# Conditioned convolution and squared-ReLU MLP layer with final normalisation

A Trainium2 kernel in raw Bass, and a series of changes to it. Each change is traced through the code, then its result is given.

The kernel keeps the residual stream in `xb` as 16 chunks of 512 columns and streams 176 weight units through `raw`, `whi` and `wlo`; ScalarE makes the high float32r part, GpSimd and later VectorE the low part, and PE adds three products per tile in `ps`. VectorE runs a GLU and a 31-tap causal convolution on each chunk in place in `xb`, while ScalarE squares the convolved chunks and GpSimd sums them for a layer norm. The MLP then runs in eight blocks: eight hidden units, followed by eight `w2_unit` calls whose two-bank results VectorE adds into `xb` with `x2`. Conditioning rows pass through `adar` and end as columns of `modb`. Each engine has its own instruction stream, ordered against the others, and against itself where needed, by semaphores that count finished instructions, such as `conv_done`, `x2_done`, `unit_done` and `wlo_done`.

## The inputs

The reference program's inputs, by name, type and shape:

~~~text
x: float32 [1, 512, 2048]
c: float32 [1, 2048]
ada_w: float32 [1, 2048, 12288]
ada_b: float32 [1, 12288]
norm1_g: float32 [1, 2048]
norm2_g: float32 [1, 2048]
mlp_w1: float32 [1, 2048, 8192]
mlp_w2: float32 [1, 8192, 2048]
final_g: float32 [2048]
conv_w_in: float32 [1, 2048, 4096]
conv_b_in: float32 [1, 4096]
conv_w_dw: float32 [1, 31, 2048]
conv_b_dw: float32 [1, 2048]
conv_ln_g: float32 [1, 2048]
conv_ln_b: float32 [1, 2048]
conv_w_out: float32 [1, 2048, 2048]
conv_b_out: float32 [1, 2048]
nsa_w_q: float32 [0, 2048, 2048]
nsa_w_kv_cmp: float32 [0, 2048, 1024]
nsa_w_kv_slc: float32 [0, 2048, 1024]
nsa_w_kv_win: float32 [0, 2048, 1024]
nsa_cmp_pe: float32 [0, 2, 32, 128]
nsa_cmp_w1: float32 [0, 2, 32, 128, 128]
nsa_cmp_w2: float32 [0, 2, 128, 128]
nsa_w_gate: float32 [0, 2048, 48]
nsa_b_gate: float32 [0, 48]
nsa_w_o: float32 [0, 2048, 2048]
pool_w: float32 [0, 4, 512, 512]
pool_b: float32 [0, 2048]
pool_scale: float32 [0, 2048]
mla_w_dq: float32 [0, 2048, 512]
mla_q_norm_g: float32 [0, 512]
mla_w_uq: float32 [0, 512, 3072]
mla_w_dkv: float32 [0, 2048, 320]
mla_kv_norm_g: float32 [0, 256]
mla_w_uk: float32 [0, 256, 2048]
mla_w_uv: float32 [0, 256, 2048]
mla_w_o: float32 [0, 2048, 2048]
~~~

## The kernel

This version passes the check below.

~~~python
from contextlib import ExitStack
import numpy as np
import concourse.bass as bass
from concourse import mybir
F32 = mybir.dt.float32
F32R = mybir.dt.float32r
ALU = mybir.AluOpType
ACT = mybir.ActivationFunctionType
ET = mybir.EngineType
P = 128
D = 2048
T = 512
KC = D // P
FF = 4 * D
BLK = 8
NBLK = FF // P // BLK
TAPS = 31
EPS = 1e-6
TILES = 16
U = TILES * P
RAW = 4
WS = 2
A0, A1, B0, B1, C0, W2_0 = 0, 8, 32, 40, 48, 56
NUNITS = C0 + 2 * BLK * NBLK
LO_POOL = B0 + 2
M_G1, M_SC2, M_SH2, M_G2 = 2 * KC, 3 * KC, 4 * KC, 5 * KC
ADA = 6 * KC
ADA_A1, ADA_B0, ADA_B1, ADA_C0 = 24, 12, 16, 12
SMALL_G1 = 2 * KC + 4
PARAMS = [("ada_b", ADA), ("norm1_g", KC), ("norm2_g", KC), ("final_g", KC), ("b_in", 2 * KC), ("b_dw", KC),
          ("ln_g", KC), ("ln_b", KC), ("b_out", KC), ("w_dw", KC * TAPS)]
COL, _n = {}, 0
for _name, _w in PARAMS:
    COL[_name] = _n
    _n += _w
NPAR = _n
def trunk_kernel(nc, xT, c, w, ada, par, out):
    x_d = xT.rearrange("(k p) t -> p k t", p=P)
    out_d = out.rearrange("(k p) t -> p k t", p=P)
    with ExitStack() as ctx:
        def sb(name, shape, dt=F32, scope=ctx):
            return scope.enter_context(nc.sbuf_tensor(name, shape, dt))
        def sem(name):
            return ctx.enter_context(nc.semaphore(name))
        xb = sb("xb", [P, KC * T])
        hhi = sb("hhi", [P, KC * T], F32R)
        hlo = sb("hlo", [P, KC * T], F32R)
        raw = sb("raw", [P, RAW, U])
        whi = sb("whi", [P, WS, U], F32R)
        wlo = sb("wlo", [P, WS, U], F32R)
        pr = sb("pr", [P, NPAR])
        mod = sb("mod", [P, ADA])
        modb = sb("modb", [P, ADA])
        b1p = sb("b1p", [P, 2 * KC])
        g1b = sb("g1b", [P, KC])
        rstd = sb("rstd", [P, T])
        ta = sb("ta", [P, T])
        tb = sb("tb", [P, T])
        sq = sb("sq", [P, T])
        ssum = sb("ssum", [P, T])
        ones = sb("ones", [P, P])
        with ExitStack() as early:
            csb = sb("csb", [P, D], scope=early)
            adar = sb("adar", [P, 2, D], scope=early)
            sig = sb("sig", [P, T], scope=early)
            acc1 = sb("acc1", [P, T], scope=early)
            s1 = sb("s1", [P, T], scope=early)
            s2 = sb("s2", [P, T], scope=early)
        dhi = sb("dhi", [P, BLK * T], F32R)
        dlo = sb("dlo", [P, BLK * T], F32R)
        ps = ctx.enter_context(nc.psum_tensor("ps", [P, 8, T], F32))
        mu = ssum
        def f(ap):
            return ap.bitcast(F32)
        def ch(buf, k, lo=0, n=T):
            return buf[:, bass.ds(k * T + lo, n)]
        def col(name, k, n=1):
            return pr[:, bass.ds(COL[name] + k, n)]
        x_in = [sem(f"x_in{i}") for i in range(4)]
        xr_in = [sem(f"xr_in{i}") for i in range(4)]
        c_in, par_in = sem("c_in"), sem("par_in")
        raw_in = [sem(f"raw_in{i}") for i in range(RAW)]
        ada_in = [sem(f"ada_in{i}") for i in range(2)]
        out_done = sem("out_done")
        ones_set = sem("ones_set")
        cs_ready = sem("cs_ready")
        whi_done = sem("whi_done")
        wlo_done = sem("wlo_done")
        unit_done = sem("unit_done")
        ada_mul = sem("ada_mul")
        ada_used = sem("ada_used")
        small = sem("small")
        xsq_done = sem("xsq_done")
        xsq_used = sem("xsq_used")
        stat_done = sem("stat_done")
        var_done = sem("var_done")
        rstd_done = sem("rstd_done")
        dv = sem("dv")
        ac = sem("ac")
        hf_ready = sem("hf_ready")
        hhi_done = sem("hhi_done")
        hlo_done = sem("hlo_done")
        sig_done = sem("sig_done")
        glu_done = sem("glu_done")
        conv_done = sem("conv_done")
        csq_done = sem("csq_done")
        s1_done = sem("s1_done")
        s2_done = sem("s2_done")
        yg_done = sem("yg_done")
        x1_done = sem("x1_done")
        x1sq_done = sem("x1sq_done")
        ss1_done = sem("ss1_done")
        relu_done = sem("relu_done")
        dsq_done = sem("dsq_done")
        dhi_done = sem("dhi_done")
        dlo_done = sem("dlo_done")
        x2_done = sem("x2_done")
        x2sq_done = sem("x2sq_done")
        ss2_done = sem("ss2_done")
        fin_done = sem("fin_done")
        block = ctx.enter_context(nc.Block())
        def loop(eng, n0, n1):
            return nc.Fori(n0, n1, engines=(eng,))
        def wait_raw(eng, q, off=0):
            eng.wait_ge(raw_in[q % RAW], 16 * (q // RAW + 1) + (16 // RAW) * off)
        def wait_ada(eng, a, off=0):
            eng.wait_ge(ada_in[a % 2], 16 * (a // 2 + 1) + 8 * off)
        @block.sync
        def _(sp):
            sp.dma_start(csb[:], c.partition_broadcast(P)).then_inc(c_in, 16)
            sp.dma_start(pr[:], par).then_inc(par_in, 16)
            for i in range(4):
                sp.dma_start(xb[:, 4 * i * T:4 * (i + 1) * T].rearrange("p (k t) -> p k t", t=T),
                             x_d[:, 4 * i:4 * i + 4, :]).then_inc(x_in[i], 16)
            def load_unit(q, off=0):
                if q >= RAW:
                    sp.wait_ge(wlo_done, q - RAW + 1 + off)
                sp.dma_start(raw[:, q % RAW:q % RAW + 1, :], w[:, bass.ds(q + off, 1), :]
                             ).then_inc(raw_in[q % RAW], 16)
            def load_ada(a, off=0):
                if a >= 2:
                    sp.wait_ge(ada_used, a - 1 + off)
                sp.dma_start(adar[:, a % 2:a % 2 + 1, :], ada[:, bass.ds(a + off, 1), :]
                             ).then_inc(ada_in[a % 2], 16)
            a = 0
            for q in range(A0, A1):
                for _ in range(4):
                    load_ada(a)
                    a += 1
                load_unit(q)
            load_unit(A1)
            load_unit(A1 + 1)
            with loop(ET.SP, 0, 6) as i:
                for s in (0, 2):
                    load_unit(A1 + 2 + s, 4 * i)
                    load_unit(A1 + 3 + s, 4 * i)
                    load_ada(2 * KC + s, 4 * i)
                    load_ada(2 * KC + s + 1, 4 * i)
            a += ADA_A1
            for j in range(8):
                load_unit(B0 + 2 + j)
                for _ in range(3 if j % 2 else 0):
                    load_ada(a)
                    a += 1
                if j % 2 == 0 and j:
                    g = j // 2 - 1
                    sp.wait_ge(hf_ready, KC + 4 * g + 4)
                    sp.dma_start(xb[:, 4 * g * T:4 * (g + 1) * T].rearrange("p (k t) -> p k t", t=T),
                                 x_d[:, 4 * g:4 * g + 4, :]).then_inc(xr_in[g], 16)
            g = 3
            sp.wait_ge(hf_ready, KC + 4 * g + 4)
            sp.dma_start(xb[:, 4 * g * T:4 * (g + 1) * T].rearrange("p (k t) -> p k t", t=T),
                         x_d[:, 4 * g:4 * g + 4, :]).then_inc(xr_in[g], 16)
            for j in range(8):
                load_unit(B1 + 2 + j)
                for _ in range(2):
                    load_ada(a)
                    a += 1
            for j in range(8):
                load_unit(C0 + 2 + j)
                for _ in range(2 if j < 6 else 0):
                    load_ada(a)
                    a += 1
            assert a == ADA
            load_unit(W2_0 + 2)
            load_unit(W2_0 + 3)
            with loop(ET.SP, 1, (NUNITS - W2_0) // RAW) as i:
                for q in range(RAW):
                    load_unit(W2_0 + q, 4 * i)
            for n in range(0, KC, 2):
                sp.wait_ge(fin_done, n + 2)
                sp.dma_start(out_d[:, n:n + 2, :], xb[:, n * T:(n + 2) * T].rearrange("p (k t) -> p k t", t=T)
                             ).then_inc(out_done, 16)
            sp.wait_ge(out_done, 16 * (KC // 2))
        @block.tensor
        def _(pe):
            def product(bank, slot, tile, xhi, xlo, first, last):
                t = slice(tile * P, (tile + 1) * P)
                out = ps[:, bank, :]
                pe.matmul(out, whi[:, slot, t], xhi, start=first, stop=False, skip_group_check=True)
                pe.matmul(out, whi[:, slot, t], xlo, start=False, stop=False, skip_group_check=True)
                return pe.matmul(out, wlo[:, slot, t], xhi, start=False, stop=last, skip_group_check=True)
            def outer_unit(q, s, h0, i=None):
                i, first = (0, s == 0) if i is None else (i, False)
                pe.wait_ge(wlo_done, 2 * i + (q + s + 1))
                for kk in range(2):
                    k = 4 * i + (2 * s + kk)
                    pe.wait_ge(hlo_done, k + (h0 + 1))
                    for o in range(8):
                        last = product(o, s, 8 * kk + o, ch(hhi, k), ch(hlo, k), first and kk == 0, False)
                last.then_inc(unit_done, 1)
            def outer_units(q, h0):
                for s in range(2):
                    outer_unit(q, s, h0)
                with loop(ET.PE, 1, 4) as i:
                    for s in range(2):
                        outer_unit(q, s, h0, i)
            def inner_unit(slot, bank, seen):
                pe.wait_ge(wlo_done, seen)
                for k in range(KC):
                    last = product(bank, slot, k, ch(hhi, k), ch(hlo, k), k == 0, k == KC - 1)
                last.then_inc(unit_done, 1)
            pe.wait_ge(ones_set, 1)
            for k in range(KC):
                pe.wait_ge(xsq_done, k + 1)
                s = pe.matmul(ps[:, 7, :], ones[:], (sq if k % 2 else sig)[:], start=k == 0, stop=k == KC - 1)
                s.then_inc(xsq_used, 1)
            pe.wait_ge(rstd_done, 1)
            outer_units(A0, 0)
            with loop(ET.PE, 0, 6) as i:
                for s in range(2):
                    pe.wait_ge(glu_done, 2 * i + (3 + s))
                    inner_unit(0, 2 * s, 4 * i + (A1 + 2 * s + 1))
                    inner_unit(1, 2 * s + 1, 4 * i + (A1 + 2 * s + 2))
            pe.wait_ge(s1_done, KC + 1)
            pe.matmul(ps[:, 6, :], ones[:], s1[:], start=True, stop=True).then_inc(stat_done, 1)
            pe.wait_ge(s2_done, KC + 1)
            pe.matmul(ps[:, 7, :], ones[:], s2[:], start=True, stop=True).then_inc(stat_done, 1)
            outer_units(B0, KC)
            for s in range(2):
                pe.wait_ge(yg_done, s + 1)
                inner_unit(s, s, B1 + s + 1)
            with loop(ET.PE, 1, 4) as i:
                for s in range(2):
                    pe.wait_ge(yg_done, 2 * i + (7 + s))
                    inner_unit(s, s, 2 * i + (B1 + s + 1))
            pe.wait_ge(ss1_done, KC)
            pe.matmul(ps[:, 2, :], ones[:], ssum[:], start=True, stop=True).then_inc(stat_done, 1)
            outer_units(C0, 2 * KC)
            def w2_unit(m, seen, wait_hidden=None):
                pe.wait_ge(wlo_done, seen)
                for nn in range(2):
                    for k in range(BLK):
                        if wait_hidden is not None and nn == 0:
                            pe.wait_ge(dlo_done, wait_hidden + (k + 1))
                        last = product(4 + 2 * (m % 2) + nn, m % 2, 8 * nn + k, ch(dhi, k), ch(dlo, k),
                                       k == 0, k == BLK - 1)
                last.then_inc(unit_done, 1)
            def w2_block(b):
                pe.wait_ge(x2_done, 16 * b + 1)
                pe.wait_ge(relu_done, 8 * b + 6)
                w2_unit(0, 16 * b + (W2_0 + 1), 8 * b)
                w2_unit(1, 16 * b + (W2_0 + 2))
                with loop(ET.PE, 1, 4) as i:
                    for s in range(2):
                        pe.wait_ge(x2_done, 16 * b + 4 * i + (2 * s - 1))
                        w2_unit(s, 16 * b + 2 * i + (W2_0 + s + 1))
            with loop(ET.PE, 0, NBLK - 1) as b:
                w2_block(b)
                with loop(ET.PE, 0, 4) as i:
                    for s in range(2):
                        pe.wait_ge(relu_done, 8 * b + 2 * i + (BLK + s - 1))
                        inner_unit(s, s, 16 * b + 2 * i + (W2_0 + BLK + s + 1))
            w2_block(NBLK - 1)
            pe.wait_ge(ss2_done, KC)
            pe.matmul(ps[:, 2, :], ones[:], ssum[:], start=True, stop=True).then_inc(stat_done, 1)
        @block.scalar
        def _(act):
            def split_hi(q, off=0):
                wait_raw(act, q, off)
                if q >= WS:
                    act.wait_ge(unit_done, q - WS + 1 + off)
                act.activation(whi[:, q % WS, :], raw[:, q % RAW, :], ACT.Copy).then_inc(whi_done, 1)
            def root(n):
                act.wait_ge(var_done, n)
                act.activation(rstd[:], ta[:], ACT.Sqrt).then_inc(rstd_done, 1)
            def h_hi(k, n):
                act.wait_ge(hf_ready, n + 1)
                act.activation(ch(hhi, k), tb[:], ACT.Copy).then_inc(hhi_done, 1)
            act.wait_ge(c_in, 16)
            act.activation(csb[:], csb[:], ACT.Silu).then_inc(cs_ready, 1)
            for k in range(KC):
                act.wait_ge(x_in[k // 4], 16)
                if k >= 2:
                    act.wait_ge(xsq_used, k - 1)
                act.activation((sq if k % 2 else sig)[:], ch(xb, k), ACT.Square).then_inc(xsq_done, 1)
            root(1)
            for j in range(8):
                h_hi(2 * j, 2 * j)
                split_hi(j)
                h_hi(2 * j + 1, 2 * j + 1)
            act.wait_ge(par_in, 16)
            def sigmoid(c, bank, n):
                act.wait_ge(glu_done, n)
                act.activation(sig[:], ps[:, bank, :], ACT.Sigmoid, bias=col("b_in", c + KC)).then_inc(sig_done, 1)
            def c_square(c):
                act.wait_ge(conv_done, c + 2)
                act.wait_ge(s2_done, c + 1)
                act.activation(sq[:], ch(xb, c), ACT.Square).then_inc(csq_done, 1)
            split_hi(8)
            act.wait_ge(unit_done, A1)
            for c in range(4):
                sigmoid(c, 2 * c + 1, c)
                if c == 0:
                    split_hi(9)
            def ada_sum(a, off):
                act.wait_ge(ada_mul, a - 2 * KC + 1 + off)
                act.activation(adar[:, a % 2, :], adar[:, a % 2, :], ACT.Copy,
                               accum_out=mod[:, bass.ds(a + off, 1)]).then_inc(ada_used, 1)
            with loop(ET.Activation, 0, 6) as i:
                for s in range(2):
                    split_hi(A1 + 2 + 2 * s, 4 * i)
                    split_hi(A1 + 3 + 2 * s, 4 * i)
                    act.wait_ge(unit_done, 4 * i + (A1 + 2 * s + 2))
                    sigmoid(2 * i + (4 + s), 2 * s + 1, 2 * i + (4 + s))
                    ada_sum(2 * KC + 2 * s, 4 * i)
                    ada_sum(2 * KC + 2 * s + 1, 4 * i)
                    c_square(2 * i + s)
            for c in range(12, KC):
                c_square(c)
            root(2)
            def z(k):
                act.wait_ge(hf_ready, KC + k + 1)
                act.wait_ge(hlo_done, KC + k)
                act.activation(sq[:], tb[:], ACT.Silu, scale=col("ln_g", k), bias=col("ln_b", k)).then_inc(ac, 1)
                act.wait_ge(ac, k + 1)
                act.activation(ch(hhi, k), sq[:], ACT.Copy).then_inc(hhi_done, 1)
            for k in range(4):
                z(k)
            for j in range(7):
                split_hi(B0 + 2 + j)
                for k in (4 + 2 * j, 5 + 2 * j):
                    if k < KC:
                        z(k)
            def gated(n, bank):
                if n:
                    act.wait_ge(x1_done, n)
                act.activation(sig[:], ps[:, bank, :], ACT.Identity, scale=modb[:, M_G1 + n:M_G1 + n + 1],
                               bias=g1b[:, n:n + 1]).then_inc(yg_done, 1)
            def x1_square(n):
                act.wait_ge(x1_done, n + 1)
                if n:
                    act.wait_ge(ss1_done, n)
                act.activation(sq[:], ch(xb, n), ACT.Square).then_inc(x1sq_done, 1)
            act.wait_ge(small, SMALL_G1)
            act.wait_ge(unit_done, B1)
            gated(0, 0)
            gated(1, 1)
            split_hi(B1 + 1)
            for n in range(2, 8):
                gated(n, n)
                x1_square(n - 2)
            x1_square(6)
            for j in range(8):
                n = 8 + j
                act.wait_ge(unit_done, B1 + j + 1)
                gated(n, j % 2)
                split_hi(B1 + j + 2)
                x1_square(n - 1)
            x1_square(15)
            root(3)
            for k in range(4):
                h_hi(k, 2 * KC + k)
            for j in range(7):
                split_hi(C0 + 2 + j)
                for k in (4 + 2 * j, 5 + 2 * j):
                    if k < KC:
                        h_hi(k, 2 * KC + k)
            def hidden(j, bank, off=0):
                n = j + off
                if j:
                    act.wait_ge(dlo_done, n)
                act.activation(ta[:], ps[:, bank, :], ACT.Relu).then_inc(relu_done, 1)
                act.wait_ge(relu_done, n + 1)
                act.activation(sq[:], ta[:], ACT.Square).then_inc(dsq_done, 1)
                act.wait_ge(dsq_done, n + 1)
                act.activation(ch(dhi, j % BLK), sq[:], ACT.Copy).then_inc(dhi_done, 1)
            act.wait_ge(ada_used, ADA)
            act.wait_ge(unit_done, W2_0)
            hidden(0, 0)
            split_hi(W2_0 + 1)
            for j in range(1, BLK):
                hidden(j, j)
            with loop(ET.Activation, 0, NBLK - 1) as b:
                for m in range(BLK):
                    split_hi(W2_0 + m + 2, 16 * b)
                for j in range(BLK):
                    act.wait_ge(unit_done, 16 * b + (W2_0 + BLK + j + 1))
                    hidden(BLK + j, j % 2, 8 * b)
                    split_hi(W2_0 + BLK + j + 2, 16 * b)
            q = W2_0 + 16 * (NBLK - 1)
            for m in range(BLK):
                if m < BLK - 2:
                    split_hi(q + m + 2)
                for n in (2 * m, 2 * m + 1):
                    act.wait_ge(x2_done, 16 * (NBLK - 1) + n + 2)
                    if n:
                        act.wait_ge(ss2_done, n)
                    act.activation(sq[:], ch(xb, n), ACT.Square).then_inc(x2sq_done, 1)
            root(4)
        @block.vector
        def _(dve):
            steps = [0]
            def chain(ins):
                steps[0] += 1
                ins.then_inc(dv, 1)
                dve.wait_ge(dv, steps[0])
            dve.memset(ones[:], 1.0).then_inc(ones_set, 1)
            dve.memset(acc1[:, 0:1], 0.0).then_inc(conv_done, 1)
            dve.wait_ge(par_in, 16)
            dve.tensor_scalar(b1p[:, 0:KC], pr[:, COL["ada_b"]:COL["ada_b"] + 2 * KC:2], 1.0, None, ALU.add
                              ).then_inc(small, 1)
            dve.tensor_scalar(b1p[:, KC:2 * KC], col("ada_b", M_SC2, KC), 1.0, None, ALU.add).then_inc(small, 1)
            def variance(bank):
                chain(dve.tensor_scalar(tb[:], ps[:, bank, :], 1.0 / D, EPS, ALU.mult, ALU.add))
                dve.reciprocal(ta[:], tb[:]).then_inc(var_done, 1)
            dve.wait_ge(xsq_used, KC)
            variance(7)
            dve.wait_ge(cs_ready, 1)
            def ada_reduce(a, off=0):
                wait_ada(dve, a, off)
                s = adar[:, a % 2, :]
                dve.scalar_tensor_tensor(s, s, 1.0, csb[:], ALU.mult, ALU.mult,
                                         accum_out=mod[:, bass.ds(a + off, 1)]).then_inc(ada_used, 1)
            def lo_part(k, n, src):
                dve.wait_ge(hhi_done, n + 1)
                dve.tensor_tensor(ch(hlo, k), src[:], f(ch(hhi, k)), ALU.subtract).then_inc(hlo_done, 1)
            def a0_chunk(k):
                first = isinstance(k, int)
                ada_reduce(0, 2 * k)
                if not first:
                    lo_part(k - 1, k - 1, tb)
                ada_reduce(1, 2 * k)
                if first:
                    dve.wait_ge(rstd_done, 1)
                dve.tensor_tensor(ta[:], ch(xb, k), rstd[:], ALU.mult).then_inc(dv, 1)
                dve.wait_ge(ada_used, 2 * k + 2)
                dve.wait_ge(small, 2 * k + 2)
                dve.scalar_tensor_tensor(modb[:, bass.ds(2 * k, 1)], mod[:, bass.ds(2 * k, 1)],
                                         b1p[:, bass.ds(k, 1)], col("norm1_g", k), ALU.add, ALU.mult
                                         ).then_inc(small, 1)
                dve.tensor_tensor(modb[:, bass.ds(2 * k + 1, 1)], mod[:, bass.ds(2 * k + 1, 1)],
                                  col("ada_b", 2 * k + 1), ALU.add).then_inc(small, 1)
                dve.wait_ge(small, 2 * k + 4)
                dve.wait_ge(dv, k + (steps[0] + 1))
                dve.tensor_scalar(tb[:], ta[:], modb[:, bass.ds(2 * k, 1)], modb[:, bass.ds(2 * k + 1, 1)],
                                  ALU.mult, ALU.add).then_inc(hf_ready, 1)
            a0_chunk(0)
            with loop(ET.DVE, 1, KC) as k:
                a0_chunk(k)
            lo_part(KC - 1, KC - 1, tb)
            steps[0] += KC
            n_small = 2 + 2 * KC
            def glu(c, bank):
                dve.wait_ge(sig_done, c + 1)
                dve.scalar_tensor_tensor(ch(xb, c), ps[:, bank, :], col("b_in", c), sig[:], ALU.add, ALU.mult
                                         ).then_inc(glu_done, 1)
            def conv(c, bank, n0):
                acc0 = ps[:, bank, :]
                def tap(j):
                    return col("w_dw", c * TAPS + j)
                dve.wait_ge(glu_done, c + 1)
                dve.tensor_scalar(acc0, ch(xb, c), tap(30), col("b_dw", c), ALU.mult, ALU.add).then_inc(dv, 1)
                dve.wait_ge(conv_done, c + 1)
                dve.tensor_scalar(acc1[:, 1:T], ch(xb, c, 0, T - 1), tap(29), None, ALU.mult).then_inc(dv, 1)
                n = 2
                for j in range(28, -1, -1):
                    s = TAPS - 1 - j
                    acc = acc1[:, s:T] if j % 2 else acc0[:, s:T]
                    dve.wait_ge(dv, n0 + (n - 1))
                    dve.scalar_tensor_tensor(acc, ch(xb, c, 0, T - s), tap(j), acc, ALU.mult, ALU.add
                                             ).then_inc(dv, 1)
                    n += 1
                dve.wait_ge(dv, n0 + n)
                dve.tensor_tensor(ch(xb, c), acc0, acc1[:], ALU.add).then_inc(conv_done, 1)
            for c in range(4):
                glu(c, 2 * c)
            with loop(ET.DVE, 0, 6) as i:
                for s in range(2):
                    conv(2 * i + s, 4 + s, 2 * TAPS * i + (steps[0] + TAPS * s))
                    glu(2 * i + (4 + s), 2 * s)
            steps[0] += 12 * TAPS
            for c in range(12, KC):
                conv(c, 4 + c % 2, steps[0])
                steps[0] += TAPS
            dve.wait_ge(stat_done, 1)
            chain(dve.tensor_scalar(mu[:], ps[:, 6, :], 1.0 / D, None, ALU.mult))
            chain(dve.tensor_tensor(ta[:], mu[:], mu[:], ALU.mult))
            dve.wait_ge(stat_done, 2)
            chain(dve.scalar_tensor_tensor(tb[:], ps[:, 7, :], 1.0 / D, ta[:], ALU.mult, ALU.subtract))
            chain(dve.tensor_scalar(tb[:], tb[:], 0.0, EPS, ALU.max, ALU.add))
            dve.reciprocal(ta[:], tb[:]).then_inc(var_done, 1)
            dve.wait_ge(ada_used, 2 * KC + ADA_A1)
            dve.tensor_tensor(modb[:, M_G1:M_G1 + KC], mod[:, M_G1:M_G1 + KC], col("ada_b", M_G1, KC), ALU.add
                              ).then_inc(small, 1)
            dve.wait_ge(small, n_small + 1)
            dve.tensor_tensor(g1b[:], modb[:, M_G1:M_G1 + KC], col("b_out", 0, KC), ALU.mult).then_inc(small, 1)
            assert n_small + 2 == SMALL_G1
            def z(k):
                dve.wait_ge(hf_ready, KC + k)
                chain(dve.tensor_tensor(ta[:], ch(xb, k), mu[:], ALU.subtract))
                if k:
                    lo_part(k - 1, KC + k - 1, sq)
                dve.tensor_tensor(tb[:], ta[:], rstd[:], ALU.mult).then_inc(hf_ready, 1)
            def split_lo(q, off=0):
                dve.wait_ge(whi_done, q + 1 + off)
                dve.tensor_tensor(wlo[:, q % WS, :], raw[:, q % RAW, :], f(whi[:, q % WS, :]), ALU.subtract
                                  ).then_inc(wlo_done, 1)
            dve.wait_ge(rstd_done, 2)
            for k in range(4):
                z(k)
            a = 2 * KC + ADA_A1
            dve.wait_ge(wlo_done, LO_POOL)
            for j in range(7):
                for k in (4 + 2 * j, 5 + 2 * j):
                    if k < KC:
                        z(k)
                if j == 5:
                    lo_part(KC - 1, 2 * KC - 1, sq)
                if j:
                    split_lo(B0 + 1 + j)
                if j % 2:
                    for _ in range(3):
                        ada_reduce(a)
                        a += 1
            split_lo(B0 + 8)
            def x1(n):
                dve.wait_ge(yg_done, n + 1)
                dve.wait_ge(xr_in[n // 4], 16)
                dve.tensor_tensor(ch(xb, n), sig[:], ch(xb, n), ALU.add).then_inc(x1_done, 1)
            def add_squares(n, done, seen, base):
                dve.wait_ge(seen, base + n + 1)
                if n == 0:
                    dve.tensor_copy(ssum[:], sq[:]).then_inc(done, 1)
                else:
                    dve.wait_ge(done, n)
                    dve.tensor_tensor(ssum[:], ssum[:], sq[:], ALU.add).then_inc(done, 1)
            x1(0)
            x1(1)
            split_lo(B1 + 1)
            for n in range(2, 8):
                x1(n)
                add_squares(n - 2, ss1_done, x1sq_done, 0)
            add_squares(6, ss1_done, x1sq_done, 0)
            for _ in range(3):
                ada_reduce(a)
                a += 1
            for j in range(8):
                x1(8 + j)
                split_lo(B1 + j + 2)
                add_squares(7 + j, ss1_done, x1sq_done, 0)
                if j < 7:
                    for _ in range(2):
                        ada_reduce(a)
                        a += 1
            add_squares(15, ss1_done, x1sq_done, 0)
            dve.wait_ge(ada_used, M_G2)
            dve.scalar_tensor_tensor(modb[:, M_SC2:M_SC2 + KC], mod[:, M_SC2:M_SC2 + KC], 1.0, b1p[:, KC:2 * KC],
                                     ALU.mult, ALU.add).then_inc(small, 1)
            dve.tensor_tensor(modb[:, M_SH2:M_SH2 + KC], mod[:, M_SH2:M_SH2 + KC], col("ada_b", M_SH2, KC), ALU.add
                              ).then_inc(small, 1)
            dve.wait_ge(small, SMALL_G1 + 2)
            dve.tensor_tensor(modb[:, M_SC2:M_SC2 + KC], modb[:, M_SC2:M_SC2 + KC], col("norm2_g", 0, KC), ALU.mult
                              ).then_inc(small, 1)
            dve.wait_ge(small, SMALL_G1 + 3)
            dve.wait_ge(stat_done, 3)
            variance(2)
            def h2(k):
                dve.wait_ge(hf_ready, 2 * KC + k)
                chain(dve.tensor_tensor(ta[:], ch(xb, k), rstd[:], ALU.mult))
                if k:
                    lo_part(k - 1, 2 * KC + k - 1, tb)
                    dve.wait_ge(hlo_done, 2 * KC + k)
                dve.tensor_scalar(tb[:], ta[:], modb[:, M_SC2 + k:M_SC2 + k + 1], modb[:, M_SH2 + k:M_SH2 + k + 1],
                                  ALU.mult, ALU.add).then_inc(hf_ready, 1)
            dve.wait_ge(rstd_done, 3)
            for k in range(4):
                h2(k)
            for j in range(7):
                for k in (4 + 2 * j, 5 + 2 * j):
                    if k < KC:
                        h2(k)
                if j == 5:
                    lo_part(KC - 1, 3 * KC - 1, tb)
                if j:
                    split_lo(C0 + 1 + j)
                for _ in range(2):
                    if a < ADA:
                        ada_reduce(a)
                        a += 1
            split_lo(C0 + 8)
            while a < ADA:
                ada_reduce(a)
                a += 1
            dve.wait_ge(ada_used, ADA)
            dve.tensor_tensor(modb[:, M_G2:M_G2 + KC], mod[:, M_G2:M_G2 + KC], col("ada_b", M_G2, KC), ALU.add
                              ).then_inc(x2_done, 1)
            def hidden_lo(j, off=0):
                dve.wait_ge(dhi_done, j + 1 + off)
                dve.tensor_tensor(ch(dlo, j % BLK), sq[:], f(ch(dhi, j % BLK)), ALU.subtract).then_inc(dlo_done, 1)
            def x2(m, off=0):
                for nn in range(2):
                    n = 2 * m + nn
                    dve.scalar_tensor_tensor(ch(xb, n), ps[:, 4 + 2 * (m % 2) + nn, :],
                                             modb[:, M_G2 + n:M_G2 + n + 1], ch(xb, n), ALU.mult, ALU.add
                                             ).then_inc(x2_done, 1)
            hidden_lo(0)
            split_lo(W2_0 + 1)
            for j in range(1, BLK):
                hidden_lo(j)
            with loop(ET.DVE, 0, NBLK - 1) as b:
                for m in range(BLK):
                    dve.wait_ge(unit_done, 16 * b + (W2_0 + m + 1))
                    if m == 0:
                        dve.wait_ge(x2_done, 16 * b + 1)
                    x2(m)
                    split_lo(W2_0 + m + 2, 16 * b)
                for j in range(BLK):
                    hidden_lo(BLK + j, 8 * b)
                    split_lo(W2_0 + BLK + j + 2, 16 * b)
            q = W2_0 + 16 * (NBLK - 1)
            for m in range(BLK):
                dve.wait_ge(unit_done, q + m + 1)
                if m == 0:
                    dve.wait_ge(x2_done, 16 * (NBLK - 1) + 1)
                x2(m)
                if m < BLK - 2:
                    split_lo(q + m + 2)
                add_squares(2 * m, ss2_done, x2sq_done, 0)
                add_squares(2 * m + 1, ss2_done, x2sq_done, 0)
            dve.wait_ge(stat_done, 4)
            variance(2)
            dve.wait_ge(rstd_done, 4)
            for n in range(KC):
                dve.scalar_tensor_tensor(ch(xb, n), ch(xb, n), col("final_g", n), rstd[:], ALU.mult, ALU.mult
                                         ).then_inc(fin_done, 1)
        @block.gpsimd
        def _(pool):
            def split_lo(q, off=0):
                pool.wait_ge(whi_done, q + 1 + off)
                pool.tensor_tensor(wlo[:, q % WS, :], raw[:, q % RAW, :], f(whi[:, q % WS, :]), ALU.subtract
                                   ).then_inc(wlo_done, 1)
            def c_sums(c):
                pool.wait_ge(conv_done, c + 2)
                pool.wait_ge(s1_done, c + 1)
                pool.tensor_tensor(s1[:], s1[:], ch(xb, c), ALU.add).then_inc(s1_done, 1)
                pool.wait_ge(csq_done, c + 1)
                pool.wait_ge(s2_done, c + 1)
                pool.tensor_tensor(s2[:], s2[:], sq[:], ALU.add).then_inc(s2_done, 1)
            pool.memset(s1[:], 0.0).then_inc(s1_done, 1)
            pool.memset(s2[:], 0.0).then_inc(s2_done, 1)
            for q in range(A0, A1 + 2):
                split_lo(q)
            pool.wait_ge(ada_used, 2 * KC)
            pool.wait_ge(cs_ready, 1)
            with loop(ET.Pool, 0, 6) as i:
                for s in range(2):
                    split_lo(A1 + 2 + 2 * s, 4 * i)
                    split_lo(A1 + 3 + 2 * s, 4 * i)
                    for a in (2 * KC + 2 * s, 2 * KC + 2 * s + 1):
                        wait_ada(pool, a, 4 * i)
                        pool.tensor_tensor(adar[:, a % 2, :], adar[:, a % 2, :], csb[:], ALU.mult
                                           ).then_inc(ada_mul, 1)
                    c_sums(2 * i + s)
            for c in range(12, KC):
                c_sums(c)
def _tiles(m, rows, cols):
    t = m.reshape(m.shape[0] // P, P, m.shape[1] // P, P)[rows][:, :, cols]
    return t.transpose(1, 0, 2, 3).reshape(P, -1)
def _units(w_in, w_out, w1, w2):
    every = list(range(KC))
    in_cols = [h * KC + c for c in range(4) for h in range(2)]
    for j in range(8):
        yield _tiles(w_in, [2 * j, 2 * j + 1], in_cols)
    for c in range(4, KC):
        for h in range(2):
            yield _tiles(w_in, every, [h * KC + c])
    for j in range(8):
        yield _tiles(w_out, [2 * j, 2 * j + 1], list(range(8)))
    for j in range(8):
        yield _tiles(w_out, every, [8 + j])
    for b in range(NBLK):
        for j in range(BLK):
            if b == 0:
                yield _tiles(w1, [2 * j, 2 * j + 1], list(range(8)))
            else:
                yield _tiles(w1, every, [BLK * b + j])
        rows = list(range(BLK * b, BLK * (b + 1)))
        for m in range(BLK):
            yield np.concatenate([_tiles(w2, rows, [2 * m + nn]) for nn in range(2)], axis=1)
def kernel(x, c, ada_w, ada_b, norm1_g, norm2_g, mlp_w1, mlp_w2, final_g, conv_w_in, conv_b_in, conv_w_dw,
           conv_b_dw, conv_ln_g, conv_ln_b, conv_w_out, conv_b_out, **other_mixers):
    import concourse.bacc as bacc
    from concourse.bass_utils import run_bass_kernel_spmd
    def chunks(v):
        return np.asarray(v).reshape(-1, P).T
    order = [h * KC + k for k in range(KC) for h in (1, 0)]
    order += [part * KC + k for part in (2, 4, 3, 5) for k in range(KC)]
    w = np.stack(list(_units(np.asarray(conv_w_in)[0], np.asarray(conv_w_out)[0],
                             np.asarray(mlp_w1)[0], np.asarray(mlp_w2)[0])))
    ada = np.ascontiguousarray(np.asarray(ada_w)[0].T.reshape(ADA, P, D)[order])
    dw = np.asarray(conv_w_dw)[0].T.reshape(KC, P, TAPS).transpose(1, 0, 2).reshape(P, -1)
    packed = {"ada_b": chunks(np.asarray(ada_b)[0])[:, order], "norm1_g": chunks(norm1_g), "norm2_g": chunks(norm2_g),
              "final_g": chunks(final_g), "b_in": chunks(conv_b_in), "b_dw": chunks(conv_b_dw),
              "ln_g": chunks(conv_ln_g), "ln_b": chunks(conv_ln_b), "b_out": chunks(conv_b_out), "w_dw": dw}
    arrays = {
        "xT": np.ascontiguousarray(np.asarray(x)[0].T),
        "c": np.ascontiguousarray(np.asarray(c)[0]),
        "w": w,
        "ada": ada,
        "par": np.ascontiguousarray(np.concatenate([packed[name] for name, _ in PARAMS], axis=1)),
    }
    nc = bacc.Bacc("TRN2", target_bir_lowering=False, num_devices=1)
    aps = {n: nc.dram_tensor(n, a.shape, F32, kind="ExternalInput").ap() for n, a in arrays.items()}
    out = nc.dram_tensor("out", (D, T), F32, kind="ExternalOutput").ap()
    trunk_kernel(nc, aps["xT"], aps["c"], aps["w"].rearrange("q p n -> p q n"),
                 aps["ada"].rearrange("a p n -> p a n"), aps["par"], out)
    r = run_bass_kernel_spmd(nc, [arrays], core_ids=[0])
    return np.ascontiguousarray(r.results[0]["out"].T).reshape(1, T, D)
~~~

## The check

Each version is built for the chip and then run in the instruction-level simulator with its race detector on. The run must end, and the outputs must be finite and agree with the reference within bounds. A version can fail by a data race (a PSUM bank conflict among them), a semaphore race, a deadlock, NaN or inf, wrong values, a read of memory that it has not written, or a refusal by the build. The simulator fills memory that was never written with NaN and refuses most reads of bytes that still belong to an earlier tile.

## Change 1, to the kernel above

~~~diff
--- before.py
+++ after.py
@@ -263,7 +263,7 @@
                 w2_unit(1, 16 * b + (W2_0 + 2))
                 with loop(ET.PE, 1, 4) as i:
                     for s in range(2):
-                        pe.wait_ge(x2_done, 16 * b + 4 * i + (2 * s - 1))
+                        pe.wait_ge(x2_done, 16 * b + 4 * i + (2 * s - 2))
                         w2_unit(s, 16 * b + 2 * i + (W2_0 + s + 1))
             with loop(ET.PE, 0, NBLK - 1) as b:
                 w2_block(b)
@@ -304,7 +304,7 @@
                 act.wait_ge(glu_done, n)
                 act.activation(sig[:], ps[:, bank, :], ACT.Sigmoid, bias=col("b_in", c + KC)).then_inc(sig_done, 1)
             def c_square(c):
-                act.wait_ge(conv_done, c + 2)
+                act.wait_ge(conv_done, c + 1)
                 act.wait_ge(s2_done, c + 1)
                 act.activation(sq[:], ch(xb, c), ACT.Square).then_inc(csq_done, 1)
             split_hi(8)
~~~

The change lowers by one the `x2_done` count that PE awaits in the inner loop of `w2_block`, and the `conv_done` count that `c_square` awaits on ScalarE. Two things are to be checked: whether both `x2` reads of a `ps` bank pair finish before `w2_unit` restarts that pair, and whether `conv`'s final write of chunk `c` in `xb` finishes before `c_square` reads it.

Each `x2(m)` is two VectorE reads of banks `4 + 2 * (m % 2) + nn`, each adding one to `x2_done` above the one from the `modb` gate write. Unit m = 2i + s rewrites the pair that `x2(m-2)` read, and that call ends at 16b + 4i + 2s - 1, so the lowered wait omits its second read. The next wait, `pe.wait_ge(wlo_done, seen)` in `w2_unit`, needs the `split_lo` that VectorE queues directly after `x2(m-2)`. The Trainium skill's PSUM page makes that queue strict FIFO, so the read is over and the pair is free.

`conv_done` gets its first increment from `dve.memset(acc1[:, 0:1], 0.0).then_inc(conv_done, 1)`, and the final add of `conv(c)` brings it to c + 2. `c_square(0)` now passes at 1, which the memset alone supplies. Its `s2_done` wait of 1 is met by GpSimd's memset of `s2`. The preceding `sigmoid` waited for `glu_done` 4, that is `glu(3)`, which VectorE runs before all 32 instructions of `conv(0)`. ScalarE therefore reads chunk 0 of `xb` unordered against the add that writes it: a data race.

Verdict: it fails with a data race.

Result: the version failed with a data race.

~~~text
RaceCondition: Single-core race (core 0)
READ(xb) without proper synchronization with prior op WRITE(xb) which is DVE instruction #154, but this READ is only synchronized with DVE instructions through #122.
Prior Instruction I-3570 : DVE TensorTensor wait:S[dv]>=R[DVE_tmp_3567] out=[dt.float32@xb_set:R[DVE_tmp_3251][[8192, 128], [1, 512]]] in=[dt.float32@ps_set+2048:[[4096, 128], [1, 512]], dt.float32@acc1_set:[[512, 128], [1, 512]]] op=AluOpType.add  update:S[conv_done]++1
Current Instruction I-2488 : ACT Activation out=[dt.float32@sq_set:[[512, 128], [1, 512]]] in=[dt.float32@xb_set:R[Activation_tmp_2486][[8192, 128], [1, 512]], 0, 1, 0] func=ActivationFunctionType.Square  update:S[csq_done]++1
~~~

## Change 2, to the kernel above

~~~diff
--- before.py
+++ after.py
@@ -632,7 +632,7 @@
             for m in range(BLK):
                 dve.wait_ge(unit_done, q + m + 1)
                 if m == 0:
-                    dve.wait_ge(x2_done, 16 * (NBLK - 1) + 1)
+                    dve.wait_ge(x2_done, 16 * (NBLK - 1))
                 x2(m)
                 if m < BLK - 2:
                     split_lo(q + m + 2)
@@ -651,7 +651,7 @@
                 pool.tensor_tensor(wlo[:, q % WS, :], raw[:, q % RAW, :], f(whi[:, q % WS, :]), ALU.subtract
                                    ).then_inc(wlo_done, 1)
             def c_sums(c):
-                pool.wait_ge(conv_done, c + 2)
+                pool.wait_ge(conv_done, c + 1)
                 pool.wait_ge(s1_done, c + 1)
                 pool.tensor_tensor(s1[:], s1[:], ch(xb, c), ALU.add).then_inc(s1_done, 1)
                 pool.wait_ge(csq_done, c + 1)
~~~

The change lowers by one the `x2_done` count that VectorE awaits before the last block's first `x2`, and the `conv_done` count that `c_sums` awaits on GpSimd. Two things are to be checked: whether every `xb` chunk written by the previous block's `x2` is complete before the last block's `x2` reads it, and whether `conv`'s final add into `xb` is complete before `c_sums` reads that chunk.

After seven blocks `x2_done` stands at 1 + 16 * 7 = 113, the 113th increment being the write of chunk 15. The lowered wait asks for 112. The line above it, `dve.wait_ge(unit_done, q + m + 1)`, asks at m = 0 for the first unit of `w2_block(NBLK - 1)`, and PE starts that unit only after `pe.wait_ge(x2_done, 16 * b + 1)` with b = 7, which is 113. Every chunk is therefore complete before the last block's `x2`.

The `acc1` memset makes `conv_done` 1, and the final add of `conv(c)` makes it c + 2. In `c_sums(0)` the wait is now 1, met by that memset, and `s1_done` 1 is met by GpSimd's own memset. The `s1` add then reads `ch(xb, 0)`; the `csq_done` wait stands after it and guards only `s2`. GpSimd's `split_lo` waits lead back through `whi_done` 12 and `unit_done` 10 to `glu_done` 3, which is `glu(2)`, queued before `conv(0)`. The read of chunk 0 has no order against the convolution's last write of it: a data race on `xb`.

Verdict: it fails with a data race.

Result: the version failed with a data race.

~~~text
RaceCondition: Single-core race (core 0)
READ(xb) without proper synchronization with prior op WRITE(xb) which is DVE instruction #154, but this READ is only synchronized with DVE instructions through #121.
Prior Instruction I-3574 : DVE TensorTensor wait:S[dv]>=R[DVE_tmp_3571] out=[dt.float32@xb_set:R[DVE_tmp_3255][[8192, 128], [1, 512]]] in=[dt.float32@ps_set+2048:[[4096, 128], [1, 512]], dt.float32@acc1_set:[[512, 128], [1, 512]]] op=AluOpType.add  update:S[conv_done]++1
Current Instruction I-4967 :  PL TensorTensor out=[dt.float32@s1_set:[[512, 128], [1, 512]]] in=[dt.float32@s1_set:[[512, 128], [1, 512]], dt.float32@xb_set:R[Pool_tmp_4972][[8192, 128], [1, 512]]] op=AluOpType.add  update:S[s1_done]++1
~~~

## Change 3, to the kernel above

~~~diff
--- before.py
+++ after.py
@@ -257,7 +257,7 @@
                                        k == 0, k == BLK - 1)
                 last.then_inc(unit_done, 1)
             def w2_block(b):
-                pe.wait_ge(x2_done, 16 * b + 1)
+                pe.wait_ge(x2_done, 16 * b)
                 pe.wait_ge(relu_done, 8 * b + 6)
                 w2_unit(0, 16 * b + (W2_0 + 1), 8 * b)
                 w2_unit(1, 16 * b + (W2_0 + 2))
@@ -304,7 +304,7 @@
                 act.wait_ge(glu_done, n)
                 act.activation(sig[:], ps[:, bank, :], ACT.Sigmoid, bias=col("b_in", c + KC)).then_inc(sig_done, 1)
             def c_square(c):
-                act.wait_ge(conv_done, c + 2)
+                act.wait_ge(conv_done, c + 1)
                 act.wait_ge(s2_done, c + 1)
                 act.activation(sq[:], ch(xb, c), ACT.Square).then_inc(csq_done, 1)
             split_hi(8)
@@ -403,7 +403,7 @@
                 if m < BLK - 2:
                     split_hi(q + m + 2)
                 for n in (2 * m, 2 * m + 1):
-                    act.wait_ge(x2_done, 16 * (NBLK - 1) + n + 2)
+                    act.wait_ge(x2_done, 16 * (NBLK - 1) + n + 1)
                     if n:
                         act.wait_ge(ss2_done, n)
                     act.activation(sq[:], ch(xb, n), ACT.Square).then_inc(x2sq_done, 1)
@@ -416,7 +416,7 @@
                 ins.then_inc(dv, 1)
                 dve.wait_ge(dv, steps[0])
             dve.memset(ones[:], 1.0).then_inc(ones_set, 1)
-            dve.memset(acc1[:, 0:1], 0.0).then_inc(conv_done, 1)
+            chain(dve.memset(acc1[:, 0:1], 0.0))
             dve.wait_ge(par_in, 16)
             dve.tensor_scalar(b1p[:, 0:KC], pr[:, COL["ada_b"]:COL["ada_b"] + 2 * KC:2], 1.0, None, ALU.add
                               ).then_inc(small, 1)
@@ -471,7 +471,7 @@
                     return col("w_dw", c * TAPS + j)
                 dve.wait_ge(glu_done, c + 1)
                 dve.tensor_scalar(acc0, ch(xb, c), tap(30), col("b_dw", c), ALU.mult, ALU.add).then_inc(dv, 1)
-                dve.wait_ge(conv_done, c + 1)
+                dve.wait_ge(conv_done, c)
                 dve.tensor_scalar(acc1[:, 1:T], ch(xb, c, 0, T - 1), tap(29), None, ALU.mult).then_inc(dv, 1)
                 n = 2
                 for j in range(28, -1, -1):
@@ -604,7 +604,8 @@
                 a += 1
             dve.wait_ge(ada_used, ADA)
             dve.tensor_tensor(modb[:, M_G2:M_G2 + KC], mod[:, M_G2:M_G2 + KC], col("ada_b", M_G2, KC), ALU.add
-                              ).then_inc(x2_done, 1)
+                              ).then_inc(small, 1)
+            dve.wait_ge(small, SMALL_G1 + 4)
             def hidden_lo(j, off=0):
                 dve.wait_ge(dhi_done, j + 1 + off)
                 dve.tensor_tensor(ch(dlo, j % BLK), sq[:], f(ch(dhi, j % BLK)), ALU.subtract).then_inc(dlo_done, 1)
@@ -622,7 +623,7 @@
                 for m in range(BLK):
                     dve.wait_ge(unit_done, 16 * b + (W2_0 + m + 1))
                     if m == 0:
-                        dve.wait_ge(x2_done, 16 * b + 1)
+                        dve.wait_ge(x2_done, 16 * b)
                     x2(m)
                     split_lo(W2_0 + m + 2, 16 * b)
                 for j in range(BLK):
@@ -632,7 +633,7 @@
             for m in range(BLK):
                 dve.wait_ge(unit_done, q + m + 1)
                 if m == 0:
-                    dve.wait_ge(x2_done, 16 * (NBLK - 1) + 1)
+                    dve.wait_ge(x2_done, 16 * (NBLK - 1))
                 x2(m)
                 if m < BLK - 2:
                     split_lo(q + m + 2)
@@ -651,7 +652,7 @@
                 pool.tensor_tensor(wlo[:, q % WS, :], raw[:, q % RAW, :], f(whi[:, q % WS, :]), ALU.subtract
                                    ).then_inc(wlo_done, 1)
             def c_sums(c):
-                pool.wait_ge(conv_done, c + 2)
+                pool.wait_ge(conv_done, c + 1)
                 pool.wait_ge(s1_done, c + 1)
                 pool.tensor_tensor(s1[:], s1[:], ch(xb, c), ALU.add).then_inc(s1_done, 1)
                 pool.wait_ge(csq_done, c + 1)
~~~

The change takes the opening increments off `conv_done` and `x2_done`, moves them to `dv` and `small`, and lowers most waits on the two semaphores by one. Two things are to be checked: whether the unedited `x2_done` wait in `w2_block`'s inner loop is reachable and covers the bank reads, and whether each lowered `conv_done` wait still implies the `conv` final add it guards.

`x2_done` now counts only `x2`, so `x2(m)` of block b ends at 16b + 2m + 2. The inner wait for unit m = 2i + s stays at 16b + 2m - 1. Both reads by `x2(m-2)` end at 16b + 2m - 2, so it covers them and also asks for the first half of `x2(m-1)`. That half needs unit m - 1, already issued by PE, and the `split_lo` in front of it depends on a `split_hi` that waits for unit m - 2. In the last block the `add_squares` calls in front of it need squares of chunks that `x2(m-2)` has written, and these wait for no unit after m - 2. The count is reached. At block entry, 16b covers all earlier reads.

The final add of `conv(c)` is now increment c + 1 of `conv_done`. `c_square` and `c_sums` wait for c + 1, so chunk c is written; `conv(c)` waits for c, so `conv(c-1)` has finished with `acc1`. The memset is awaited inside `chain`.

The gate write is increment 40 of `small`, exactly `SMALL_G1 + 4`, awaited before any `x2`. VectorE's 16b and ScalarE's `16 * (NBLK - 1) + n + 1` name the same `x2` writes as they did with the extra increment.

Verdict: it passes the check.

Result: the version passed the check.

## Change 4, to the kernel above

~~~diff
--- before.py
+++ after.py
@@ -263,7 +263,7 @@
                 w2_unit(1, 16 * b + (W2_0 + 2))
                 with loop(ET.PE, 1, 4) as i:
                     for s in range(2):
-                        pe.wait_ge(x2_done, 16 * b + 4 * i + (2 * s - 1))
+                        pe.wait_ge(x2_done, 16 * b + 4 * i + (2 * s - 2))
                         w2_unit(s, 16 * b + 2 * i + (W2_0 + s + 1))
             with loop(ET.PE, 0, NBLK - 1) as b:
                 w2_block(b)
~~~

The change lowers by one the `x2_done` count that PE awaits before each `w2_unit` in the inner loop of `w2_block`. Two things are to be checked: whether the second `x2` read of a `ps` bank pair is complete before `w2_unit` overwrites that pair, and whether the waits left before that `w2_unit`, `wlo_done` included, order it after that read.

The `modb` gate write gives `x2_done` its first increment, and each `x2(m)` adds two while reading banks `4 + 2 * (m % 2) + nn`. Unit m = 2i + s of block b rewrites the pair read by `x2(m-2)`, whose second read is increment 16b + 4i + 2s - 1. The lowered count is one less, so this wait covers the `nn = 0` read only.

`w2_unit` itself begins with `pe.wait_ge(wlo_done, seen)`, where `seen` is `W2_0` + 16b + m + 1. Increment q + 1 of `wlo_done` belongs to unit q, so this one is the `split_lo` of unit `W2_0` + 16b + m. In VectorE's loop `split_lo(W2_0 + m + 2, 16 * b)` follows `x2(m)`, so the split for unit m comes after both halves of `x2(m-2)`; the last block has the same pair of lines for m from 0 to 5, which serves units 2 to 7. The Trainium skill's PSUM page has VectorE's queue strict FIFO and engine-attached increments firing on completion. The `nn = 1` read is therefore finished when PE passes, and the banks are free.

Verdict: it passes the check.

Result: the version passed the check.

## Change 5, on top of change 3

This one passes the check and is taken as given; later changes start from it.

~~~diff
--- before.py
+++ after.py
@@ -263,7 +263,7 @@
                 w2_unit(1, 16 * b + (W2_0 + 2))
                 with loop(ET.PE, 1, 4) as i:
                     for s in range(2):
-                        pe.wait_ge(x2_done, 16 * b + 4 * i + (2 * s - 1))
+                        pe.wait_ge(x2_done, 16 * b + 4 * i + (2 * s - 2))
                         w2_unit(s, 16 * b + 2 * i + (W2_0 + s + 1))
             with loop(ET.PE, 0, NBLK - 1) as b:
                 w2_block(b)
~~~

## Change 6, on top of change 5

~~~diff
--- before.py
+++ after.py
@@ -416,7 +416,7 @@
                 ins.then_inc(dv, 1)
                 dve.wait_ge(dv, steps[0])
             dve.memset(ones[:], 1.0).then_inc(ones_set, 1)
-            chain(dve.memset(acc1[:, 0:1], 0.0))
+            dve.memset(acc1[:, 0:1], 0.0).then_inc(conv_done, 1)
             dve.wait_ge(par_in, 16)
             dve.tensor_scalar(b1p[:, 0:KC], pr[:, COL["ada_b"]:COL["ada_b"] + 2 * KC:2], 1.0, None, ALU.add
                               ).then_inc(small, 1)
~~~

The change makes the `acc1` memset increment `conv_done` again instead of passing through `chain`, and leaves every `conv_done` wait as it was. Two things are to be checked: whether `conv_done` at `c + 1` implies that `conv`'s final write of chunk `c` is complete before `c_square` and `c_sums` read `xb`, and whether `conv_done` at `c` implies that `acc1` is free for `conv(c)` to rewrite.

The memset raises `conv_done` to 1 before any convolution, so the final add of `conv(c)` makes it c + 2, while `c_square` and `c_sums` wait for c + 1. At c = 0 the memset alone satisfies both. In `c_sums(0)`, `s1_done` 1 comes from GpSimd's own memset, and the `split_lo` waits before it lead back through `unit_done` 10 to `glu_done` 3, which is `glu(2)`, ahead of `conv(0)` on VectorE. The `s1` add reads `ch(xb, 0)` with no order against the add that ends `conv(0)`: a data race.

`c_square(0)` has the same fault on ScalarE. It is met later, because it stands behind an `ada_sum` that waits for `ada_mul` 2, the product GpSimd issues just before its `s1` add, and that 2048-element pass runs first.

For `acc1`, a count of c now means the memset and `conv(0)` to `conv(c-2)`, so the wait omits the read of `acc1[:]` that ends `conv(c-1)`. This first concerns `conv(1)`, whose write is queued behind the end of `conv(0)`; the GpSimd read is not held behind it.

Verdict: it fails with a data race.

Result: the version failed with a data race.

~~~text
RaceCondition: Single-core race (core 0)
READ(xb) without proper synchronization with prior op WRITE(xb) which is DVE instruction #154, but this READ is only synchronized with DVE instructions through #121.
Prior Instruction I-3568 : DVE TensorTensor wait:S[dv]>=R[DVE_tmp_3565] out=[dt.float32@xb_set:R[DVE_tmp_3249][[8192, 128], [1, 512]]] in=[dt.float32@ps_set+2048:[[4096, 128], [1, 512]], dt.float32@acc1_set:[[512, 128], [1, 512]]] op=AluOpType.add  update:S[conv_done]++1
Current Instruction I-4960 :  PL TensorTensor out=[dt.float32@s1_set:[[512, 128], [1, 512]]] in=[dt.float32@s1_set:[[512, 128], [1, 512]], dt.float32@xb_set:R[Pool_tmp_4965][[8192, 128], [1, 512]]] op=AluOpType.add  update:S[s1_done]++1
~~~
